# A change to a kernel

A Trainium2 kernel in raw Bass. Each change is traced through the code before it is run; then its result is given, and at the end why.

## The inputs

From the reference program:

~~~python
D_MODEL = 1024
BATCH = 1
SEQ = 256
DEPTH = 2
MEM_LEN = 256
N_EVEN = (DEPTH + 1) // 2
N_ODD = DEPTH // 2
MIX_WIDTH = D_MODEL
A_WIDTH = MIX_WIDTH // 2
A_CONV = 3
B_WIDTH = MIX_WIDTH - A_WIDTH
POOL_WINDOWS = (2, 4, 8, 16)
B_GROUP = B_WIDTH // len(POOL_WINDOWS)
IN_COLS = 3 * A_WIDTH + B_WIDTH
C_CONV = 31
XATTN_HEADS = 4
XATTN_HEAD_DIM = D_MODEL // XATTN_HEADS
D_FF = ((8 * D_MODEL // 3 + 255) // 256) * 256
N_EXPERTS = 8
TOP_K = 2
D_FF_EXPERT = 7 * D_MODEL // 2
EPS = 1e-6
HEAD_DIM = 64
ROPE_DIM = HEAD_DIM // 4
ROPE_THETA = 500000.0
NORM_EPS = 1e-6
NEG_INF = -1e30
FORCE_SCORE = 1e6
MOBA_HEADS = D_MODEL // (2 * HEAD_DIM)
MOBA_BLOCK = 256
MOBA_TOPK = 3
MOBA_QCHUNK = 32
DIFF_HEADS = D_MODEL // (4 * HEAD_DIM)
DIFF_VDIM = 2 * HEAD_DIM
DIFF_QCHUNK = 128
MOBA_W = MOBA_HEADS * HEAD_DIM
DIFF_QK_W = DIFF_HEADS * 2 * HEAD_DIM
DIFF_V_W = DIFF_HEADS * DIFF_VDIM
EVEN_IN = 3 * MOBA_W + 2 * DIFF_QK_W + DIFF_V_W
EVEN_MIX = MOBA_W + DIFF_V_W
def setup_inputs(seed=0):
    out = dict(first_inputs(seed))
    for name, value in second_inputs(seed + 1).items():
        if name != "x":
            out[name + "_2"] = value
    return out
def setup_inputs(seed=0):
    import zlib
    import numpy as np
    out = dict(_drawn_inputs(seed))
    spreads = {}
    factors = {'ev_pool_scale': 3.487,
     'od_ln_g': 2.895,
     'od_ln_b': 3.144,
     'xa_norm': 8.0,
     'xa_norm_mem': 3.671,
     'norm1_g_2': 8.0,
     'norm2_g_2': 4.464,
     'final_g_2': 8.281,
     'ev_lambda_2': 8.0,
     'ev_subln_g_2': 8.0,
     'od_cmp_pos_2': 5.312,
     'od_cmp_b1_2': 52.304,
     'od_cmp_b2_2': 64.0,
     'moe_bg_2': 8.0,
     'moe_be_2': 8.0}
    for name, (base, spread) in spreads.items():
        noise = np.random.default_rng([zlib.crc32(name.encode()), seed]).standard_normal(out[name].shape)
        drawn = base * np.exp(spread * noise) if base else spread * noise
        out[name] = jnp.asarray(drawn.astype(out[name].dtype))
    for name, factor in factors.items():
        out[name] = (out[name] * factor).astype(out[name].dtype)
    return out
~~~

## The kernel

This version passes the check below. Parts that the changes do not touch are left out, as marked.

~~~python
from contextlib import ExitStack
import concourse.bass as bass
import numpy as np
from concourse import mybir
F32 = mybir.dt.float32
I32 = mybir.dt.int32
BF16 = mybir.dt.bfloat16
ALU = mybir.AluOpType
ACT = mybir.ActivationFunctionType
AX = mybir.AxisListType
P = 128
T = 256
TC = T // P
D = 1024
KD = D // P
# ... lines 16 to 22 left out
E1, E1_FF = 8, 3584
# ... lines 24 to 27 left out
CMP_L, CMP_S, CMP_F = 32, 16, 256
NCMP = (T - CMP_L) // CMP_S + 1
# ... lines 30 to 33 left out
WBLK = 512
SLOT = KD * WBLK
HSTEP = 512
HC = HSTEP // P
CONST = {}
def _lay(**parts):
    at = 0
# ... lines 41 to 47 left out
TOP = 2
CAPS = [min(T, TOP * T // (i + 1) + 1 & ~1) for i in range(E1)]
# ... lines 50 to 52 left out
        at, n = CONST[name]
# ... lines 54 to 119 left out
        self.b, self.n, self.freed, self.before = b, n, freed, before
class Block:
    def __init__(self, slot, landed, loads):
        self.slot, self.landed, self.loads = slot, landed, loads
        self.release = None
class Stage:
    pass
def stacked_blocks_kernel(nc, A, consts_dram, counts_dram, slots_dram, out):
    with ExitStack() as ctx:
# ... lines 129 to 134 left out
        xn = sb("xn", [P, KD, T])
        memT = sb("memT", [P, KD, T])
        z = sb("z", [P, 16, T])
        kT = sb("kT", [P, KD, T])
        vtok = sb("vtok", [P, TC, D])
        sq = sb("sq", [P, KD, T])
# ... lines 141 to 164 left out
        order = sb("order", [1, E1], I32)
# ... lines 166 to 175 left out
        hid = att[:, 0:2 * HC * T].rearrange("p (n j t) -> p n j t", n=2, j=HC)
        sg = att[:, 8 * T:10 * T].rearrange("p (n t) -> p n t", n=2)
# ... lines 178 to 185 left out
        rows = sq.rearrange("p a t -> p (a t)")[:, 0:ROW_TILES * P].rearrange("p (n d) -> p n d", n=ROW_TILES)
        counts = kT[:, 0:4, :]
        pool_w = vtok.rearrange("p c d -> p (c d)")[:, 0:4 * P].rearrange("p (g d) -> p g d", g=4)
        memn = sq
        xn_tok = vtok
# ... lines 191 to 198 stand in the diff
        load_rank = kT[:, 7, 32:32 + E1]
        slot = kT[:, 7, 64:64 + TC * E1].rearrange("p (c e) -> p c e", c=TC)
        weight = kT[:, 7, 96:96 + TC * E1].rearrange("p (c e) -> p c e", c=TC)
        order_f = kT[:, 7, 128:128 + E1]
# ... lines 203 to 209 stand in the diff
            at, n = CONST[name]
            return const[:, at:at + n]
        def col(name, k, n=1):
            at = ROW_AT[name] + k
            return cols[:, at:at + n]
# ... lines 215 to 218 left out
        bank_full = [sem(f"bank_full{b}") for b in range(8)]
        bank_free = [sem(f"bank_free{b}") for b in range(8)]
        tokens_landed = sem("tokens_landed")
# ... lines 222 to 225 left out
        h_ready = sem("h_ready")
# ... lines 227 to 235 left out
        sg_ready = sem("sg_ready")
        hid_ready = sem("hid_ready")
        hid_used = sem("hid_used")
        ada_ready = sem("ada_ready")
# ... lines 240 to 251 left out
        xtok_ready = sem("xtok_ready")
        gather_ready = sem("gather_ready")
        gathered = sem("gathered")
        y_ready = sem("y_ready")
        scatter_ready = sem("scatter_ready")
# ... lines 257 to 269 left out
        tally = {}
        free_n = [0] * 8
        last_fill = [None] * 8
        def fill(b, freed=None):
            bank_n[b] += 1
            if freed is None:
                free_n[b] += 1
                freed = (bank_free[b], free_n[b])
            last_fill[b] = Fill(b, bank_n[b], freed, last_fill[b])
            return last_fill[b]
        turn_at = [0]
        def fill_turn(freed=None):
            turn_at[0] = (turn_at[0] + 1) % 4
            return fill(turn_at[0], freed)
        def count(sem, n):
            at = tally.get(sem.name, 0)
            tally[sem.name] = at + n
            return at
        def counted(sem):
            return tally.get(sem.name, 0)
        blocks = []
        slot_n = [0] * SLOTS
        def block(*loads):
            s = len(blocks) % SLOTS
            slot_n[s] += len(loads)
            b = Block(s, 16 * slot_n[s], loads)
            blocks.append(b)
            return b
# ... lines 298 to 301 left out
        def col_load(W, at, n=WBLK, to=0):
            src = W[:, at:at + n].rearrange("(k p) n -> p k n", p=P)
            return lambda b: (kblk(b)[:, :, to:to + n], src)
        def row_load(W, at, n=WBLK, to=0):
            src = W[at:at + n, :].rearrange("(k p) n -> p k n", p=P)
# ... lines 307 to 331 left out
        def norm(h_at, to_xn=True):
            st = Stage()
            st.h = h_at
            st.sq = count(sq_ready, 4)
            st.var = count(var_ready, 1)
            st.xn = count(xn_ready, KD) if to_xn else None
            st.fill = fill_turn((var_ready, st.var + 1))
# ... lines 339 to 347 stand in the diff
            n_sg = 0
            for s in range(n_steps):
                x = Stage()
# ... lines 351 to 379 stand in the diff
            count(sg_ready, n_sg), count(hid_used, n_steps)
            return st
        turn_fills = [fill_turn((h_ready, count(h_ready, 1) + 1)) for _ in range(8)]
        col_fills = [fill_turn((cols_ready, i + 1)) for i in range(2)]
# ... lines 384 to 432 left out
        def ffn_load(s, n):
            gu, at = A["ev_ffn_gu"][0], s * HSTEP
            return [col_load(gu, at, n)], [col_load(gu, D_FF + at, n)]
        def y_fills():
# ... lines 437 to 443 stand in the diff
        pw1 = Stage()
        pw1.units = []
        for i in range(4):
            b = block(col_load(A["od_pw1_w"][0], i * T, T), col_load(A["od_pw1_w"][0], D + i * T, T, T))
            fs = [fill_turn((glu_ready, 2 * i + 2)), fill_turn((sg_ready, count(sg_ready, 2) + 2))]
            pw1.units += [(b, u, fs[u]) for u in range(2)]
            b.release = (bank_full[fs[1].b], fs[1].n)
        pw1.sg = counted(sg_ready) - KD
# ... lines 452 to 454 left out
        conv.sq, conv.root = count(sq_ready, 4), count(var_ready, 1)
# ... lines 456 to 459 left out
        norm_moe = norm(cross1.out.end)
        route1 = Stage()
        route1.fill = fill_turn()
# ... lines 463 to 504 stand in the diff
            st = Stage()
            st.l = l
            st.norm = norm(h_at)
            st.route = Stage()
# ... lines 509 to 511 left out
            st.route.bfills = [fill_turn((comb_ready, count(comb_ready, 1) + 1)) for _ in range(E2 // 2)]
            def pair(W, s):
                return [(lambda e, j: lambda b: (kblk(b)[:, :, j * E2_FF:(j + 1) * E2_FF],
                                                 W[l, e].rearrange("(k p) n -> p k n", p=P)))(2 * s + j, j)
# ... lines 516 to 522 stand in the diff
            return st
        W2 = A["ev_w_in_2"][0]
        ev2 = Stage()
        ev2.norm = norm(counted(h_ready))
# ... lines 527 to 559 left out
        ev2.sq, ev2.root = count(sq_ready, 2), count(var_ready, DIFF_H)
# ... lines 561 to 571 left out
        b.release = (bank_full[fs[1].b], fs[1].n)
        od2.kc, od2.vc = Stage(), Stage()
        od2.kc.units, od2.vc.units = [(b, 0, fs[0])], [(b, 1, fs[1])]
# ... lines 575 to 635 left out
        for name, n, t in ROWS:
            src, r0 = vector_rows(name), ROW_AT[name] % P
# ... lines 638 to 661 left out
        block_ = ctx.enter_context(nc.Block())
        @block_.sync
        def _(sp):
# ... lines 665 to 685 stand in the diff
        @block_.gpsimd
        def _(pool):
            nc.gpsimd.memset(ones[:], 1.0).then_inc(ones_set, 1)
            nc.gpsimd.memset(zeros[:], 0.0).then_inc(ones_set, 1)
            n = 0
            for i in range(CONV_POOL):
# ... lines 692 to 697 left out
                for j in range(1, C_CONV):
# ... lines 699 to 702 left out
                    last = nc.gpsimd.tensor_tensor(y, y, conv_tmp[:, i, :], ALU.add)
                    last.then_inc(pool_step if j < C_CONV - 1 else conv_ready, 1)
# ... lines 705 to 708 left out
        def _(pe):
            def open_bank(f):
                if f.before is not None:
                    pe.wait_ge(*f.before.freed)
                return PSB[f.b]
            def landed(b):
                pe.wait_ge(slot_landed[b.slot], b.landed)
# ... lines 716 to 751 left out
            def pe_attention(st):
# ... lines 753 to 769 left out
                def values(j):
# ... lines 771 to 780 left out
                    if j.last:
                        mm.then_inc(bank_full[j.o_fill.b], 1)
# ... lines 783 to 797 left out
            def pe_cross(st, own_kv):
                pe_norm(st.norm)
                if own_kv:
                    pe_memory_kv(st.kv)
                pe_linear(st.q, xn, normed(st.norm))
# ... lines 803 to 809 stand in the diff
                    ps = open_bank(f)
# ... lines 811 to 817 stand in the diff
                landed(x.down)
                if weighted:
                    pe.wait_ge(hid_ready, st.hid + x.at + x.n)
                else:
                    for f in x.units:
                        pe.wait_ge(*f.freed)
                for j in range(x.n):
                    for m in range(KD):
                        mm = nc.tensor.matmul(PSB[st.y[m // 2].b][:, m % 2 * T:(m % 2 + 1) * T],
# ... lines 827 to 864 stand in the diff
                        for u, (u0, w) in enumerate(st.tiles):
                            mm = nc.tensor.matmul(ps[:, k % 2 * T:(k % 2 + 1) * T], y_slot[0:w, u, k * P:(k + 1) * P],
                                                  scatter[0:w, u, :], start=u == 0, stop=u == len(st.tiles) - 1)
                    mm.then_inc(bank_full[f.b], 1)
# ... lines 869 to 873 left out
            def close_y(st):
                for f in st.y:
                    nc.tensor.matmul(PSB[f.b], zeros[:, 0:P], zeros[:], start=False, stop=True,
                                     skip_group_check=True).then_inc(bank_full[f.b], 1)
            def ada_sums(adas):
                for a in adas:
                    pe.wait_ge(ada_ready, a.n + 1)
                    ps = open_bank(a.fill)
                    for j in range(WBLK // P):
                        mm = nc.tensor.matmul(ps[:, j:j + 1], ada_acc(a.i)[:, j * P:(j + 1) * P], ones[:, 0:1],
                                              start=True, stop=True)
                    mm.then_inc(bank_full[a.fill.b], 1)
            def pe_route(st, W, n, bias=None):
# ... lines 887 to 893 left out
                mm.then_inc(bank_full[st.fill.b], 1)
# ... lines 895 to 969 left out
            sums(conv.var, sq, lambda k: pe.wait_ge(sq_ready, conv.sq + k // 2 + 1) if k % 2 == 0 else None)
# ... lines 971 to 975 left out
            for i, f in enumerate(xtok_fills):
# ... lines 977 to 980 left out
                mm.then_inc(bank_full[f.b], 1)
# ... lines 982 to 989 left out
            mm.then_inc(bank_full[route1.sort_fill.b], 1)
            pe.wait_ge(sort_ready, 1)
            pe_spread(route1.bfills[:E1 // 2], weight)
# ... lines 993 to 1011 stand in the diff
            pe_linear(r[0], xn, normed(ev2.norm))
            pe_linear(r[1], xn, None)
            rotate(r[0], 0)
            pe_token_linear(ev2.va, xn)
# ... lines 1016 to 1023 left out
            nc.tensor.matmul(ps[:, 0:2], ones[0:1, :], lam[0:1, 6:8], start=True, stop=True)\
                .then_inc(bank_full[ev2.lam_fill.b], 1)
# ... lines 1026 to 1028 left out
            for i, f in enumerate(ev2.sub_fills):
                pe.wait_ge(sq_ready, ev2.sq + i // 2 + 1)
                ps = open_bank(f)
                nc.tensor.matmul(ps[:, 0:T], ones[:], sq[:, i, :], start=True, stop=True).then_inc(bank_full[f.b], 1)
# ... lines 1033 to 1108 left out
        def _(act):
            def full(f):
                act.wait_ge(bank_full[f.b], f.n)
                return PSB[f.b]
# ... lines 1113 to 1134 left out
            def act_attention(st):
                def exps(j):
                    act.wait_ge(score_ready, st.score + j.i + 1)
                    p = p_att[:, j.i % PBUF]
                    for c in range(TC):
                        ins = nc.scalar.activation(p[:, c, 0:j.W], p[:, c, 0:j.W], ACT.Exp,
                                                   bias=mx[:, j.i % PBUF, c:c + 1], accum_out=den[:, j.i % PBUF, c:c + 1])
                    ins.then_inc(exp_ready, 1)
# ... lines 1143 to 1149 left out
                def output(j):
                    if j.last:
                        ps = full(j.o_fill)
                        src, dst = j.evac
# ... lines 1154 to 1156 left out
                        nc.scalar.copy(dst, ps).then_inc(mix_ready, 1)
# ... lines 1158 to 1170 left out
            def act_cross(st, own_kv):
                normalise(st.norm)
                if own_kv:
# ... lines 1174 to 1188 stand in the diff
                    nc.scalar.copy(z[:, 2 * u:2 * u + 2, :], full(f).rearrange("p (c t) -> p c t", c=2))\
                        .then_inc(comb_ready, 1)
            def act_route(st, *parts):
                act.wait_ge(route_step, st.step + 1)
                for v in parts:
                    ins = nc.scalar.activation(v, v, ACT.Exp)
                ins.then_inc(route_step, 1)
# ... lines 1196 to 1200 left out
            act.dma_start(x_tok, A["x"][0].rearrange("(c p) d -> p c d", p=P)).then_inc(tokens_landed, 16)
            act.dma_start(const[:], consts_dram).then_inc(const_landed, 16)
            act.dma_start(m_tok, A["mem"][0].rearrange("(c p) d -> p c d", p=P)).then_inc(tokens_landed, 16)
            for dst, src in SMALL:
                act.dma_start(dst, src).then_inc(small_landed, 16)
            for i, f in enumerate(col_fills):
                full(f)
                for t in range(4 * i, min(4 * i + 4, ROW_TILES)):
                    n = ROW_FILL[t]
                    ins = nc.scalar.copy(cols[:, t * P:t * P + n], PSB[f.b][:, t % 4 * P:t % 4 * P + n])
                ins.then_inc(cols_ready, 1)
# ... lines 1212 to 1214 left out
            act.wait_ge(xn_ready, norm_ev.xn + KD)
            squares(norm_mem, memT)
            copy_units(ev_in, pairs(z))
            for i, f in enumerate(pool_fills):
                full(f)
                for g in range(2 * i, 2 * i + 2):
                    ins = nc.scalar.activation(mixed[:, 4 + g, :], PSB[f.b][:, g % 2 * T:(g % 2 + 1) * T], ACT.Identity,
                                               scale=col("ev_pool_scale", g))
                ins.then_inc(pooled_out, 1)
# ... lines 1224 to 1228 left out
            for i in range(4):
# ... lines 1230 to 1233 left out
                for c in range(2):
                    nc.scalar.activation(sg[:, c, :], PSB[f.b][:, c * T:(c + 1) * T], ACT.Sigmoid,
                                         bias=col("od_pw1_b", KD + 2 * i + c)).then_inc(sg_ready, 1)
# ... lines 1237 to 1248 left out
            act.dma_start(slot_const, slots_dram).then_inc(slots_landed, 16)
            act_route(route1, flat(0, TC, E1))
            for i, f in enumerate(xtok_fills):
# ... lines 1252 to 1265 stand in the diff
            nc.scalar.activation(lam[0:1, 4:6], lam[0:1, 2:4], ACT.Exp).then_inc(lam_step, 1)
            r = ev2.ropes
            copy_units(r[0], pairs(z))
# ... lines 1269 to 1285 left out
            for i, st in enumerate(od2.kv):
# ... lines 1287 to 1289 left out
                for b, c, f in st.vu:
                    nc.scalar.copy(vtok[:, c, i * KW:(i + 1) * KW], full(f)[:, 0:KW]).then_inc(proj_ready, 1)
# ... lines 1292 to 1294 left out
            for i, st in enumerate(od2.kv):
                for u, f in enumerate(st.dup_fills):
                    nc.scalar.copy(kT[:, 4 * i + 2 * u:4 * i + 2 * u + 2, :],
                                   full(f).rearrange("p (c t) -> p c t", c=2)).then_inc(dup_ready, 1)
# ... lines 1299 to 1321 left out
        def _(dve):
# ... lines 1323 to 1331 left out
            def full(f):
                dve.wait_ge(bank_full[f.b], f.n)
                return PSB[f.b]
# ... lines 1335 to 1387 left out
            def dve_attention(st):
                def scores(j):
# ... lines 1390 to 1393 left out
                    if j.mask is None:
                        ins = nc.vector.tensor_scalar(p, ps, j.scale, None, ALU.mult)
                    else:
                        ins = nc.vector.scalar_tensor_tensor(p, ps, j.scale, j.mask, ALU.mult, ALU.add)
                    ins.then_inc(bank_free[j.s_fill.b], 1)
# ... lines 1399 to 1402 left out
                def probs(j):
# ... lines 1404 to 1409 left out
                    for c in range(TC):
                        ins = nc.vector.tensor_scalar(p[:, c, :], p[:, c, :], d[:, c:c + 1], None, ALU.mult)
                    ins.then_inc(prob_ready, 1)
# ... lines 1413 to 1423 left out
            def dve_cross(st, own_kv):
                normalise(st.norm, vec("xa_norm", st.l * KD))
                if own_kv:
                    norm_memory(st.l)
# ... lines 1428 to 1434 stand in the diff
                    dve.wait_ge(*st.before)
# ... lines 1436 to 1451 stand in the diff
                    ins = nc.vector.scalar_tensor_tensor(scatter[0:w, u, :], z[0:w, E1 + st.i, :], token_no[0:w, u:u + 1],
                                                         z[0:w, st.i, :], ALU.is_equal, ALU.mult)
                ins.then_inc(scatter_ready, 1)
            def add_scattered(st):
                dve.wait_ge(h_ready, st.h)
                for i, f in enumerate(st.out):
                    hp = h[:, 2 * i:2 * i + 2, :]
                    nc.vector.tensor_tensor(hp, full(f).rearrange("p (c t) -> p c t", c=2), hp, ALU.add)\
                        .then_inc(h_ready, 1)
            def ada_columns(adas):
                for a in adas:
                    l, b = a.i // ADA_BLOCKS, a.i % ADA_BLOCKS
                    c0 = b * (WBLK // P)
                    nc.vector.tensor_tensor(mod[:, l].rearrange("p m k -> p (m k)")[:, c0:c0 + 4], full(a.fill)[:, 0:4],
                                            col("ada_b_2", l * 6 * KD + c0, 4), ALU.add)\
                        .then_inc(bank_free[a.fill.b], 1)
            def ada_sum(adas):
                for a in adas:
                    dve.wait_ge(slot_landed[a.block.slot], a.block.landed)
                    w, y = kblk(a.block), ada_acc(a.i)
                    chain(nc.vector.tensor_scalar(y, w[:, 0, :], cs[:, 0:1], None, ALU.mult))
                    for k in range(1, KD):
                        ins = nc.vector.scalar_tensor_tensor(y, w[:, k, :], cs[:, k:k + 1], y, ALU.mult, ALU.add)
                        if k < KD - 1:
                            chain(ins)
                    ins.then_inc(ada_ready, 1)
            def ada_step(x):
                ada_columns(x.ada)
                for a in x.ada:
                    freed(a.fill)
                ada_sum(x.ada_in)
# ... lines 1483 to 1504 left out
            def dve_route1(st):
                f = st.fill
                v = logit[:, :, 0:E1]
                nc.vector.tensor_copy(v, full(f)[:, 0:TC * E1].rearrange("p (c n) -> p c n", c=TC))\
                    .then_inc(bank_free[f.b], 1)
# ... lines 1510 to 1518 left out
                nc.vector.tensor_copy(kT[:, 7, 0:(TC + 1) * E1], full(f)[:, 0:(TC + 1) * E1]).then_inc(bank_free[f.b], 1)
# ... lines 1520 to 1528 left out
                nc.vector.tensor_copy(order[:], order_f[0:1, :]).then_inc(order_ready, 1)
                chain(nc.vector.scalar_tensor_tensor(slot_of, slot_of, 1.0, rank, ALU.add, ALU.mult))
                for src, dst in ((slot_of, slot), (comb[:, :, 0:E1], weight)):
                    for c in range(TC):
                        chain(nc.vector.tensor_tensor(prod, is_ith, src[:, c, :].unsqueeze(1).to_broadcast([P, E1, E1]),
                                                      ALU.mult))
# ... lines 1535 to 1541 stand in the diff
                src = full(f)[:, 0:TC * n].rearrange("p (c n) -> p c n", c=TC)
                gl, el = logit[:, :, 0:EG], logit[:, :, EG:n]
                nc.vector.tensor_copy(logit[:], src).then_inc(bank_free[f.b], 1)
                freed(f)
# ... lines 1546 to 1638 left out
            def convolve(chunks, j0, j1):
                for j in range(j0, j1):
                    for k in chunks:
# ... lines 1642 to 1644 left out
                        else:
                            after(tap[k])
                            ins = nc.vector.scalar_tensor_tensor(y, x, w, y, ALU.mult, ALU.add)
# ... lines 1648 to 1653 left out
            for i in range(4):
                f = pw1.units[2 * i][2]
                full(f)
                for c in range(2):
                    k = 2 * i + c
                    dve.wait_ge(sg_ready, pw1.sg + k + 1)
# ... lines 1660 to 1672 left out
            nc.vector.tensor_scalar(rstd, full(f)[:, 0:T], 1.0 / D, None, ALU.mult).then_inc(bank_free[f.b], 1)
# ... lines 1674 to 1682 left out
                                               ALU.mult, ALU.mult).then_inc(centred, 1)
            add_chunks([f for b, u, f in pw2.units], vec("od_pw2_b"), ALU.add)
            dve_cross(cross1, False)
# ... lines 1686 to 1707 stand in the diff
            prod = sq[0:1, 0, 0:2 * HD].rearrange("p (i d) -> p i d", i=2)
            chain(nc.vector.tensor_tensor(prod, lamrow[0:1, 0:4:2, :], lamrow[0:1, 1:4:2, :], ALU.mult))
            nc.vector.tensor_reduce(lam[0:1, 2:4], prod, AX.X, ALU.add).then_inc(lam_step, 1)
            dve.wait_ge(lam_step, 2)
            for i in range(2):
                last = step(nc.vector.tensor_tensor(lam[0:1, 6 + i:7 + i], lam[0:1, 5:6], lam[0:1, 4:5], ALU.subtract))
# ... lines 1714 to 1718 left out
            nc.vector.tensor_copy(lam[:, 0:2], full(f)[:, 0:2]).then_inc(bank_free[f.b], 1)
# ... lines 1720 to 1738 left out
            for i, pos in enumerate(("pos_k", "pos_v")):
                for o in range(2):
                    half, other = slice(o * HD, (o + 1) * HD), slice((1 - o) * HD, (2 - o) * HD)
                    step(nc.vector.memset(cmp_blk[i][other, :, o], 0.0))
                    for c in range(2):
                        src = z[half, 8 + 2 * i + c, :].rearrange("p (n b) -> p b n", b=CMP_S)
                        for a in range(2):
                            ls = slice(a * CMP_S, (a + 1) * CMP_S)
                            ins = nc.vector.tensor_tensor(
# ... lines 1748 to 1782 left out
~~~

## The check

Each version is built for the chip and then run in the instruction-level simulator with its race detector on. The run must end, and the outputs must be finite and agree with the reference within bounds. A version can fail by a data race, a semaphore race, a deadlock, NaN or inf, wrong values, a read of memory that it has not written, or a refusal by the build. The simulator fills memory that was never written with NaN and refuses most reads of bytes that still belong to an earlier tile. The race detector takes semaphore waits and drains, with what follows from them, as order. Queue order serves between TensorE's matmuls and transposes, except in the row-tile case below; on another engine it does not order a compute instruction's write after an earlier compute instruction's read, whatever the distance. It also counts as data races, when nothing orders them, two engines on one PSUM bank and 32-partition quadrant, reads included; two matmuls from different row tiles of one tiling mode into one bank and quadrant; and two Pool instructions in which different Q7 cores both read or both write the same 16 partitions, the cores being counted from each operand's start partition. A wait on an engine's compute instruction covers its earlier compute instructions. Most reads of SBUF or PSUM bytes last written under another tensor's name are refused, padding included.

## Change 1, to the kernel above

~~~diff
--- before.py
+++ after.py
@@ -191,8 +191,11 @@
         y_slot = memT.rearrange("p k t -> p (k t)").rearrange("p (u d) -> p u d", u=TC)
         slot_const = kT.rearrange("p k t -> p (k t)")[:, 0:SLOT_CONST]
         slot_no, earlier, token_no = (slot_const[:, 0:T], slot_const[:, T:T + P], slot_const[:, T + P:])
-        gather = kT[:, 2:4, :]
+        gather = (kT[:, 2:4, :],
+                  kT[:, 6, :].rearrange("p (c n) -> p c n", c=TC))
         scatter = kT[:, 4:6, :]
+        x_small = sq.rearrange("p k t -> p (k t)")[:, 2 * WBLK:2 * WBLK + KD * CAPS[E1 // 2]].rearrange(
+            "p (k n) -> p k n", k=KD)
         sort = kT[:, 6, :].rearrange("p (i e) -> p i e", e=E1)
         slot_of = kT[:, 7, 0:TC * E1].rearrange("p (c e) -> p c e", c=TC)
         n_tokens = kT[:, 7, TC * E1:TC * E1 + E1]
@@ -203,7 +206,7 @@
         def flat(i, g, n):
             return rt[:, i].rearrange("p c n -> p (c n)")[:, 0:g * n].rearrange("p (g n) -> p g n", g=g)
         def ada_acc(i):
-            return sq.rearrange("p k t -> p (k t)")[:, i % 4 * WBLK:(i % 4 + 1) * WBLK]
+            return sq.rearrange("p k t -> p (k t)")[:, i % 2 * WBLK:(i % 2 + 1) * WBLK]
         mixed = xn
         PSB = [ctx.enter_context(nc.psum_tensor(f"bank{b}", [P, 512], F32))[:] for b in range(8)]
         def con(name):
@@ -339,9 +342,21 @@
             return st
         ADA_BLOCKS = 6 * D // WBLK
         ada_made, ada_left = [0], []
-        def ffn_steps(n_hidden, gate_up, down, n_ada=0, after_first=None):
+        def ada_block():
+            a = Stage()
+            a.i = ada_made[0]
+            a.block = block(col_load(A["ada_w_2"][a.i // ADA_BLOCKS], a.i % ADA_BLOCKS * WBLK))
+            a.n = count(ada_ready, 1)
+            a.block.release = (ada_ready, a.n + 1)
+            ada_made[0] += 1
+            return a
+        def ada_turn(x, a, next_fill):
+            x.ada, x.ada_in = list(ada_left), [a] if a else []
+            for given in x.ada:
+                given.fill = next_fill()
+            ada_left[:] = x.ada_in
+        def ffn_steps(n_hidden, gate_up, down, n_ada=0):
             st = Stage()
-            st.width = T
             n_steps = -(-n_hidden // HSTEP)
             st.steps = []
             st.sg, st.used = counted(sg_ready), counted(hid_used)
@@ -351,29 +366,15 @@
                 x.n = min(HSTEP, n_hidden - s * HSTEP) // P
                 g, u = gate_up(s, x.n * P)
                 x.gate, x.up = block(*g), block(*u)
-                if s < n_ada:
-                    a = Stage()
-                    a.i = ada_made[0]
-                    a.block = block(col_load(A["ada_w_2"][a.i // ADA_BLOCKS], a.i % ADA_BLOCKS * WBLK))
-                    ada_made[0] += 1
+                a = ada_block() if s < n_ada else None
                 x.down = block(*down(s, x.n * P))
                 x.units = [fill_turn() for _ in range(x.n)]
                 x.at = n_sg
                 n_sg += x.n
-                if s == 0 and after_first is not None:
-                    after_first()
                 f = x.units[-1]
                 x.gate.release = x.up.release = (bank_full[f.b], f.n)
                 x.used = x.down.release = (hid_used, st.used + s + 1)
-                x.ada, x.ada_in = list(ada_left), []
-                for given in x.ada:
-                    given.fill = fill_turn()
-                ada_left.clear()
-                if s < n_ada:
-                    a.n = count(ada_ready, 1)
-                    a.block.release = (ada_ready, a.n + 1)
-                    x.ada_in.append(a)
-                    ada_left.append(a)
+                ada_turn(x, a, fill_turn)
                 st.steps.append(x)
             st.n_steps, st.n_units = n_steps, n_sg
             st.before = (hid_used, st.used) if st.used else None
@@ -437,7 +438,7 @@
             return [fill(4 + i, (h_ready, count(h_ready, 1) + 1)) for i in range(4)]
         ffn = ffn_steps(D_FF, ffn_load, lambda s, n: [row_load(A["ev_ffn_down"][0], s * HSTEP, n)],
                         n_ada=D_FF // HSTEP)
-        ffn.units = [f for x in ffn.steps for f in x.units]
+        ffn.units = [(f, T) for x in ffn.steps for f in x.units]
         ffn.y = y_fills()
         ffn.h = counted(h_ready)
         norm_od = norm(ffn.h)
@@ -463,42 +464,64 @@
         route1.n, route1.comb = count(route_ready, 1), counted(comb_ready)
         route1.step = count(route_step, 2)
         gu1, dn1 = A["od_moe_gu"][0], A["od_moe_down"][0]
-        moe1_first = len(blocks)
         def moe_col(at):
             return lambda b: lambda e: (kblk(b), gu1[e, :, at:at + WBLK].rearrange("(k p) n -> p k n", p=P))
         def moe_row(at):
             return lambda b: lambda e: (rblk(b), dn1[e, at:at + WBLK, :].rearrange("(k p) n -> p k n", p=P))
-        def four_fills(sem):
-            return [fill_turn((sem, count(sem, 1) + 1)) for _ in range(4)]
-        xtok_fills = four_fills(xtok_ready)
+        xtok_fills = [fill_turn((xtok_ready, count(xtok_ready, 1) + 1)) for _ in range(4)]
         route1.sort_fill = fill_turn()
         route1.bfills = [fill_turn((comb_ready, count(comb_ready, 1) + 1)) for _ in range(E1)]
-        moe1 = []
-        gather_fills = four_fills(gathered)
-        for i, cap in enumerate(CAPS):
-            prev = moe1[-1] if moe1 else None
+        pair_at = [0]
+        def fill_pair(freed=None):
+            pair_at[0] = 1 - pair_at[0]
+            return fill(pair_at[0], freed)
+        def four_fills(sem):
+            return [fill_pair((sem, count(sem, 1) + 1)) for _ in range(4)]
+        def sorted_expert(i, turn):
+            st = Stage()
+            st.i, st.turn, st.width = i, turn, CAPS[i]
+            st.x, st.take = (xn, x_small)[turn % 2], gather[turn % 2]
+            st.tiles = [(u * P, min(P, CAPS[i] - u * P)) for u in range(-(-CAPS[i] // P))]
+            return st
+        def add_fills(st):
+            st.h = counted(h_ready)
+            st.out = four_fills(h_ready)
+        N1 = E1_FF // HSTEP
+        moe1 = [sorted_expert((n // 2, E1 - 1 - n // 2)[n % 2], n) for n in range(E1)]
+        assert all(len(st.tiles) == 1 for st in moe1[1::2])
+        moe1_steps, moe1_blocks, moe1_hid = [], [], counted(hid_used)
+        for st in moe1[:2]:
+            st.gather = four_fills(gathered)
+        for pair in range(E1 // 2):
             first_block = len(blocks)
-            def scatter_fills(prev=prev):
-                if prev is not None:
-                    prev.h = counted(h_ready)
-                    prev.out = four_fills(h_ready)
-            st = ffn_steps(E1_FF, lambda s, n: ([moe_col(s * HSTEP)], [moe_col(E1_FF + s * HSTEP)]),
-                           lambda s, n: [moe_row(s * HSTEP)], after_first=scatter_fills,
-                           n_ada=min(E1_FF // HSTEP, 2 * ADA_BLOCKS - ada_made[0]))
-            st.i, st.width, st.gather, st.blocks = i, cap, gather_fills, (first_block, len(blocks))
-            st.tiles = [(u * P, min(P, cap - u * P)) for u in range(-(-cap // P))]
-            st.y = [fill(4 + n, (y_ready, count(y_ready, 1) + 1)) for n in range(2 * len(st.tiles))]
-            last, f = st.steps[-1], st.y[-1]
-            last.used = last.down.release = (bank_full[f.b], f.n)
-            tally[hid_used.name] -= 1
-            if prev is not None:
-                st.before = prev.steps[-1].used
-            gather_fills = four_fills(gathered) if i + 1 < E1 else None
-            moe1.append(st)
-        moe1_units = [f for st in moe1 for x in st.steps for f in x.units]
-        moe1[-1].h = counted(h_ready)
-        moe1[-1].out = four_fills(h_ready)
-        moe1_last = len(blocks)
+            for s in range(N1):
+                for st in moe1[2 * pair:2 * pair + 2]:
+                    x = Stage()
+                    x.st, x.n, x.first, x.last = st, HC, s == 0, s == N1 - 1
+                    x.gate, x.up = block(moe_col(s * HSTEP)), block(moe_col(E1_FF + s * HSTEP))
+                    a = ada_block() if st.turn % 2 == 0 and ada_made[0] < 2 * ADA_BLOCKS else None
+                    x.down = block(moe_row(s * HSTEP))
+                    x.gate.expert = x.up.expert = x.down.expert = st.turn % 2
+                    x.at = count(sg_ready, HC)
+                    x.units = [fill_pair() for _ in range(HC)]
+                    if x.last and st.turn + 2 < E1:
+                        moe1[st.turn + 2].gather = four_fills(gathered)
+                    ada_turn(x, a, fill_pair)
+                    if x.first:
+                        st.y = [fill((4, 2)[st.turn % 2] + n, (y_ready, count(y_ready, 1) + 1))
+                                for n in range(2 * len(st.tiles))]
+                        if pair:
+                            add_fills(moe1[st.turn - 2])
+                    f = x.units[-1]
+                    x.gate.release = x.up.release = (bank_full[f.b], f.n)
+                    f = st.y[-1]
+                    x.used = x.down.release = (bank_full[f.b], f.n) if x.last else (hid_used, count(hid_used, 1) + 1)
+                    moe1_steps.append(x)
+            moe1_blocks.append((first_block, len(blocks)))
+        for st in moe1[-2:]:
+            add_fills(st)
+        moe1_units = [(f, x.st.width) for x in moe1_steps for f in x.units]
+        moe1_first, moe1_last = moe1_blocks[0][0], moe1_blocks[-1][1]
         final1 = norm(counted(h_ready), False)
         count(h_ready, 4)
         def experts(l, h_at):
@@ -516,7 +539,7 @@
                         for j in range(2)]
             st.ffn = ffn_steps(E2 * E2_FF, lambda s, n: (pair(A["moe_w_gate_2"], s), pair(A["moe_w_up_2"], s)),
                                lambda s, n: [row_load(A["moe_w_down_2"][l].rearrange("e f d -> (e f) d"), s * HSTEP)])
-            st.ffn.units = [f for x in st.ffn.steps for f in x.units]
+            st.ffn.units = [(f, T) for x in st.ffn.steps for f in x.units]
             st.ffn.hid = count(hid_ready, len(st.ffn.units))
             st.ffn.y = y_fills()
             st.h = counted(h_ready)
@@ -665,21 +688,23 @@
             def free_slot(i):
                 if i >= SLOTS:
                     sp.wait_ge(*blocks[i - SLOTS].release)
-            def load(i, expert=None):
+            def load(i, experts_of_pair=None):
                 b = blocks[i]
                 for l in b.loads:
                     place = l(b)
-                    dst, src = place if isinstance(place, tuple) else place(expert)
+                    dst, src = place if isinstance(place, tuple) else place(experts_of_pair[b.expert])
                     sp.dma_start(dst, src).then_inc(slot_landed[b.slot], 16)
+            sp.wait_ge(tokens_landed, 32)
             for i in range(moe1_first):
                 free_slot(i)
                 load(i)
             sp.wait_ge(order_ready, 1)
-            for st in moe1:
-                expert = sp.value_load(order[0:1, st.i:st.i + 1], min_val=0, max_val=E1 - 1)
-                for i in range(*st.blocks):
+            for pair, its_blocks in enumerate(moe1_blocks):
+                experts_of_pair = [sp.value_load(order[0:1, st.i:st.i + 1], min_val=0, max_val=E1 - 1)
+                                   for st in moe1[2 * pair:2 * pair + 2]]
+                for i in range(*its_blocks):
                     free_slot(i)
-                    load(i, expert)
+                    load(i, experts_of_pair)
             for i in range(moe1_last, len(blocks)):
                 free_slot(i)
                 load(i)
@@ -803,7 +828,7 @@
                 pe.wait_ge(proj_ready, st.q.end)
                 pe_attention(st.att)
                 pe_linear(st.out, mixed, lambda k: pe.wait_ge(mix_ready, st.att.mix + k // 2 + 1))
-            def gate_up(x, w=T):
+            def gate_up(x, src=xn, w=T):
                 landed(x.gate)
                 landed(x.up)
                 for j, f in enumerate(x.units):
@@ -811,7 +836,7 @@
                     for half, b in ((0, x.gate), (1, x.up)):
                         for k in range(KD):
                             mm = nc.tensor.matmul(ps[:, half * T:half * T + w], kblk(b)[:, k, j * P:(j + 1) * P],
-                                                  xn[:, k, 0:w], start=k == 0, stop=k == KD - 1)
+                                                  src[:, k, 0:w], start=k == 0, stop=k == KD - 1)
                     mm.then_inc(bank_full[f.b], 1)
             def down(st, s, weighted):
                 x = st.steps[s]
@@ -827,38 +852,39 @@
                                               rblk(x.down)[:, j, m * P:(m + 1) * P], hid[:, s % 2, j, :],
                                               start=False, stop=False, skip_group_check=True)
                 mm.then_inc(hid_used, 1)
-            def slot_down(st, s):
-                x = st.steps[s]
+            def slot_down(n):
+                x = moe1_steps[n]
+                st = x.st
                 landed(x.down)
                 for f in x.units:
                     pe.wait_ge(*f.freed)
-                first, last = s == 0, s == st.n_steps - 1
-                if first:
+                if x.first:
                     for f in st.y:
                         open_bank(f)
                 for j in range(x.n):
+                    ends = x.last and j == x.n - 1
                     for u, (u0, w) in enumerate(st.tiles):
                         for half in range(2):
                             f = st.y[2 * u + half]
-                            mm = nc.tensor.matmul(PSB[f.b][0:w, :], hid[:, s % 2, j, u0:u0 + w],
+                            mm = nc.tensor.matmul(PSB[f.b][0:w, :], hid[:, n % 2, j, u0:u0 + w],
                                                   rblk(x.down)[:, j, half * 512:(half + 1) * 512],
-                                                  start=first and j == 0, stop=last and j == x.n - 1)
-                            if last and j == x.n - 1:
+                                                  start=x.first and j == 0, stop=ends)
+                            if ends:
                                 mm.then_inc(bank_full[f.b], 1)
-                if not last:
+                if not x.last:
                     mm.then_inc(hid_used, 1)
             def gather_tokens(st):
-                pe.wait_ge(gather_ready, st.i + 1)
+                pe.wait_ge(gather_ready, st.turn + 1)
                 for i, f in enumerate(st.gather):
                     ps = open_bank(f)
                     for k in range(2 * i, 2 * i + 2):
                         for c in range(TC):
                             mm = nc.tensor.matmul(ps[:, k % 2 * T:k % 2 * T + st.width], xn_tok[:, c, k * P:(k + 1) * P],
-                                                  gather[:, c, 0:st.width], start=c == 0, stop=c == TC - 1)
+                                                  st.take[:, c, 0:st.width], start=c == 0, stop=c == TC - 1)
                     mm.then_inc(bank_full[f.b], 1)
             def scatter_slots(st):
                 pe.wait_ge(*st.y[-1].freed)
-                pe.wait_ge(scatter_ready, st.i + 1)
+                pe.wait_ge(scatter_ready, st.turn + 1)
                 for i, f in enumerate(st.out):
                     ps = open_bank(f)
                     for k in range(2 * i, 2 * i + 2):
@@ -993,19 +1019,22 @@
             pe_spread(route1.bfills[E1 // 2:], slot)
             pe.wait_ge(xtok_ready, 4)
             gather_tokens(moe1[0])
-            for st in moe1:
-                pe.wait_ge(*st.gather[-1].freed)
-                for s, x in enumerate(st.steps):
-                    gate_up(x, st.width)
-                    if s == 0 and st.i:
-                        scatter_slots(moe1[st.i - 1])
-                    ada_sums(x.ada)
-                    if s == st.n_steps - 1 and st.i + 1 < E1:
-                        gather_tokens(moe1[st.i + 1])
-                    if s:
-                        slot_down(st, s - 1)
-                slot_down(st, st.n_steps - 1)
-            scatter_slots(moe1[-1])
+            gather_tokens(moe1[1])
+            for n, x in enumerate(moe1_steps):
+                st = x.st
+                if x.first:
+                    pe.wait_ge(*st.gather[-1].freed)
+                gate_up(x, st.x, st.width)
+                if x.last and st.turn + 2 < E1:
+                    gather_tokens(moe1[st.turn + 2])
+                ada_sums(x.ada)
+                if n:
+                    slot_down(n - 1)
+                if x.first and st.turn >= 2:
+                    scatter_slots(moe1[st.turn - 2])
+            slot_down(len(moe1_steps) - 1)
+            for st in moe1[-2:]:
+                scatter_slots(st)
             pe_norm(final1)
             pe_norm(ev2.norm)
             r = ev2.ropes
@@ -1174,15 +1203,16 @@
                     act_memory_kv(st.kv)
                 copy_units(st.q, pairs(z))
                 act_attention(st.att)
-            def act_gates(units, first=0, last=None, w=T):
+            def act_gates(units, first=0, last=None):
                 for i in range(first, len(units) if last is None else last):
-                    ps = full(units[i])
+                    f, w = units[i]
+                    ps = full(f)
                     if i >= 2:
-                        act.wait_ge(*units[i - 2].freed)
+                        act.wait_ge(*units[i - 2][0].freed)
                     nc.scalar.activation(sg[:, i % 2, 0:w], ps[:, 0:w], ACT.Silu).then_inc(sg_ready, 1)
             def act_gathered(st):
                 for i, f in enumerate(st.gather):
-                    nc.scalar.copy(xn[:, 2 * i:2 * i + 2, 0:st.width],
+                    nc.scalar.copy(st.x[:, 2 * i:2 * i + 2, 0:st.width],
                                    full(f).rearrange("p (c t) -> p c t", c=2)[:, :, 0:st.width]).then_inc(gathered, 1)
             def act_spread(st):
                 for u, f in enumerate(st.bfills):
@@ -1252,14 +1282,24 @@
                 nc.scalar.copy(xn_tok[:, i // 2, i % 2 * 512:(i % 2 + 1) * 512], full(f)).then_inc(xtok_ready, 1)
             act_spread(route1)
             act_gathered(moe1[0])
-            for st in moe1:
-                act_gates(moe1_units, st.i * st.n_units, (st.i + 1) * st.n_units, st.width)
-                if st.i + 1 < E1:
-                    act_gathered(moe1[st.i + 1])
+            act_gathered(moe1[1])
+            def act_y(st):
+                if st.turn:
+                    full(moe1[st.turn - 1].out[-1])
                 for u, (u0, w) in enumerate(st.tiles):
                     for half in range(2):
                         nc.scalar.copy(y_slot[0:w, u, half * 512:(half + 1) * 512], full(st.y[2 * u + half])[0:w, :])\
                             .then_inc(y_ready, 1)
+            for n, x in enumerate(moe1_steps):
+                st = x.st
+                act_gates(moe1_units, n * HC, (n + 1) * HC)
+                if x.last and st.turn + 2 < E1:
+                    act_gathered(moe1[st.turn + 2])
+                if x.last and st.turn % 2:
+                    act_y(moe1[st.turn - 1])
+                if x.first and st.turn >= 2 and st.turn % 2 == 0:
+                    act_y(moe1[st.turn - 1])
+            act_y(moe1[-1])
             normalise(final1)
             normalise(ev2.norm)
             act.wait_ge(lam_step, 1)
@@ -1428,7 +1468,7 @@
                 dve_attention(st.att)
                 add_units(st.out)
             def gated(st, s, expert=None):
-                x, w = st.steps[s], st.width
+                x = st.steps[s]
                 if s >= 2:
                     dve.wait_ge(*st.steps[s - 2].used)
                 elif st.before is not None:
@@ -1436,16 +1476,27 @@
                 for j, f in enumerate(x.units):
                     ps = full(f)
                     dve.wait_ge(sg_ready, st.sg + x.at + j + 1)
-                    hj = hid[:, s % 2, j, 0:w]
-                    nc.vector.tensor_tensor(hj, sg[:, (x.at + j) % 2, 0:w], ps[:, T:T + w], ALU.mult)\
+                    hj = hid[:, s % 2, j, :]
+                    nc.vector.tensor_tensor(hj, sg[:, (x.at + j) % 2, :], ps[:, T:2 * T], ALU.mult)\
                         .then_inc(bank_free[f.b], 1)
                     if expert is not None:
                         freed(f)
                         nc.vector.tensor_tensor(hj, hj, expert(s, j), ALU.mult).then_inc(hid_ready, 1)
-            def take_slots(i):
+            def gated_slots(n):
+                x, w = moe1_steps[n], moe1_steps[n].st.width
+                if n >= 2:
+                    dve.wait_ge(*moe1_steps[n - 2].used)
+                else:
+                    dve.wait_ge(hid_used, moe1_hid)
+                for j, f in enumerate(x.units):
+                    ps = full(f)
+                    dve.wait_ge(sg_ready, x.at + j + 1)
+                    nc.vector.tensor_tensor(hid[:, n % 2, j, 0:w], sg[:, j % 2, 0:w], ps[:, T:T + w], ALU.mult)\
+                        .then_inc(bank_free[f.b], 1)
+            def take_slots(st):
                 for c in range(TC):
-                    ins = nc.vector.tensor_scalar(gather[:, c, 0:CAPS[i]], slot_no[:, 0:CAPS[i]], slot[:, c, i:i + 1],
-                                                  None, ALU.is_equal)
+                    ins = nc.vector.tensor_scalar(st.take[:, c, 0:st.width], slot_no[:, 0:st.width],
+                                                  slot[:, c, st.i:st.i + 1], None, ALU.is_equal)
                 ins.then_inc(gather_ready, 1)
             def weigh_slots(st):
                 for u, (u0, w) in enumerate(st.tiles):
@@ -1535,7 +1586,8 @@
                         chain(nc.vector.tensor_reduce(dst[:, c, :], prod, AX.X, ALU.add))
                 nc.vector.tensor_scalar(slot, slot, -1.0, None, ALU.add).then_inc(sort_ready, 1)
                 dve.wait_ge(sort_ready, 1)
-                take_slots(0)
+                take_slots(moe1[0])
+                take_slots(moe1[1])
             def dve_route2(st):
                 f = st.fill
                 n = EG + E2
@@ -1686,22 +1738,27 @@
             normalise(norm_moe, vec("od_norm_moe"))
             dve_route1(route1)
             dve.wait_ge(comb_ready, route1.comb + E1)
-            for st in moe1:
-                gated(st, 0)
-                if st.i:
-                    add_scattered(moe1[st.i - 1])
-                weigh_slots(st)
-                if st.i + 1 < E1:
-                    take_slots(st.i + 1)
-                ada_step(st.steps[0])
-                for s in range(1, st.n_steps):
-                    gated(st, s)
-                    ada_step(st.steps[s])
+            for n, x in enumerate(moe1_steps):
+                st = x.st
+                gated_slots(n)
+                ada_step(x)
+                if x.first and st.turn % 2 == 0:
+                    if st.turn:
+                        add_scattered(moe1[st.turn - 2])
+                        weigh_slots(moe1[st.turn - 1])
+                elif x.first:
+                    if st.turn >= 2:
+                        add_scattered(moe1[st.turn - 2])
+                    weigh_slots(moe1[st.turn - 1])
+                    for after_next in moe1[st.turn + 1:st.turn + 3]:
+                        take_slots(after_next)
             for l in range(2):
                 for w, name in enumerate(("norm1_g_2", "norm2_g_2")):
                     last = step(nc.vector.scalar_tensor_tensor(scol[:, l, w, :], mod[:, l, 1 + 3 * w, :], 1.0,
                                                                col(name, l * KD, KD), ALU.add, ALU.mult))
             after(last)
+            add_scattered(moe1[-2])
+            weigh_slots(moe1[-1])
             add_scattered(moe1[-1])
             normalise(final1, vec("final_norm"), to=h)
             normalise(ev2.norm, lambda k: scol[:, 0, 0, k:k + 1], lambda k: mod[:, 0, 0, k:k + 1])
~~~

### Trace

1. Diff order.
- `gather` becomes a pair (kT rows 2:4, row 6); `x_small` is placed in sq; `ada_acc` goes from four 512-float slots to two.
- `ada_block`/`ada_turn` are factored out; `after_first` and `st.width` leave `ffn_steps`; units become `(f, T)` pairs.
- moe1 runs eight experts as four interleaved pairs: `fill_pair` on banks 0 and 1, y on 4..7 or 2..3, 56 steps.
- SP waits `tokens_landed` 32, then loads two expert numbers per pair.
- PE `gate_up`, `slot_down`, `gather_tokens`, `scatter_slots` and the loop change; ACT gets `act_y`; DVE gets `gated_slots`, `take_slots(st)` and a new loop order.

2. Sizes. `512//(i+1)+1 & ~1` gives CAPS 256, 256, 170, 128, 102, 86, 74, 64. Turns take experts 0,7,1,6,2,5,3,4. Odd turns have widths 64, 74, 86, 102: one tile each, so the assert holds. x_small spans floats 1024 to 1024+8*102 = 1840 of sq's 2048; `ada_acc` ends at 1024. gather[1] is 2x128 in row 6, widest use 102. slot and weight are in row 7, scatter in rows 4:6, `slot_const` is 386 floats in rows 0 and 1. Nothing overlaps except `sort` in row 6.

3. Does gather[1] overwrite a live `sort`? DVE writes it at the end of `dve_route1`, after `full(f)` of the sort fill (so PE's matmul has finished), after chained instructions, and after `dve.wait_ge(sort_ready, 1)`, which covers earlier DVE instructions. Closed.

4. Does x_small overwrite a live sq? ACT writes after PE's `gather_tokens(moe1[1])`, which waits `gather_ready` 2, signalled by DVE behind its routing work. PE's norm matmuls on sq precede that fill, and ACT's squares are its own and were awaited through them. Closed. Bytes written under sq are read under sq.

5. Two ada slots. `ffn_steps` makes 2816//512 = 5 sums and the sixth step takes the leftover. moe1 makes 19 at even n, through n=36; n=37 takes the last. Before `ada_sum(i)`, DVE has run `ada_columns` with `full(a.fill)` for i-1, so PE has read i-2, which owns the same slot. Closed.

6. Does the fill count on banks 0/1 match issue order? Builder per step: four units, four gathers if last, ada, then out if first. PE: `gate_up`, `gather_tokens`, `ada_sums`, `slot_down(n-1)`, `scatter_slots`. Same order. `bank_free` is raised by DVE for units and then ada; gathers use `gathered`, outs use `h_ready`. h counts are assigned for turns 0..5, then 6 and 7; DVE adds in that order. y fills have banks 4..7 and 2..3 alone during moe1; turn 1's first `open_bank` on 2 and 3 waits the earlier fill's `freed`.

7. First trips. n=0: PE waits gather(0), fills units into xn's product; DVE waits `hid_used` at `moe1_hid`, the ffn total. n=1..6 keep `hid[:, n%2]` behind `moe1_steps[n-2].used`. n=7 is turn 1 first: PE reads x_small after its gather is freed. DVE then runs `weigh_slots(moe1[0])`, take(2) and take(3). Both gather buffers were read by PE before unit 0 filled, which DVE has waited. Hence n=7 is safe.

8. Pair boundary. n=12 is turn 0 last: PE does gate_up(12), gather(2) (`gather_ready` 3 was given at n=7), and ACT copies to xn after those matmuls. n=13 does the same with x_small and gather(3). PE then runs slot_down(12), which raises y banks 4..7. ACT's `act_y(moe1[0])` comes after gathered(3), and PE's gather banks need only ACT's copies and DVE's unit releases, so no cycle. n=14: slot_down(13), then scatter(0): y_ready 4 from `act_y(0)`, scatter_ready 1 from n=7. DVE adds turn 0 after gated_slots(14), whose `used` for 12 is y's last full bank.

9. y_slot has one buffer for two experts. Can ACT's `act_y(1)` at n=14 overtake scatter(0)? `full(moe1[st.turn - 1].out[-1])` waits PE's last scatter matmul. Does that wait deadlock? scatter(0) needs out banks freed by `add_scattered(0)` on DVE, which needs gates(14); ACT issues those before `act_y(1)`. No cycle.

10. n=21: scatter(1) needs scatter_ready 2, from `weigh_slots(moe1[1])` at n=14 behind `add_scattered(0)`; that add waited all outs, so `scatter` was free. DVE adds 1, weighs 2, takes 4 and 5, PE's gathers 2 and 3 being long past. At n=27 `act_y(2)` waits out of turn 1, filled at n=21.

11. End: n=49 adds 5 and weighs 6; n=55 ACT does `act_y(6)`. PE slot_down(55), scatter(6), scatter(7). DVE adds 6, weighs 7, adds 7, each meeting its counterpart. ACT's `act_y(7)` waits out of 6. Turn 6 is one tile, so it uses only banks 4 and 5. y_ready is counted by turn and raised by turn. Later writes to z wait on the norm of h, beyond weigh(7).

12. sg and hid_used. `x.at = count(sg_ready, HC)` is absolute, and `j % 2` equals ACT's `i % 2` as HC is 4. ACT waits `units[i - 2][0].freed`. The last step of a turn takes no `hid_used` count and PE raises none there; later stages take `counted(hid_used)` consistently.

13. SP. SLOTS is left out. Ada blocks yield tuples, so `b.expert` is not asked of them. Eight value loads remain eight. Two ACT token loads give `tokens_landed` 32; none of the printed ACT lines makes those loads wait on SP.

14. Engines: PSUM is touched by PE, ACT and DVE only, and the changed matmuls' outputs start at partition 0, in `slot_down` with w at most 128. PE's two gate halves finish one group before the next starts.

15. Forecast: the riskiest new access is ACT's `y_slot` write between paired experts, closed by `full(moe1[st.turn - 1].out[-1])`; next is x_small in sq, closed by the gather fills. No fault was found in the printed lines; the left-out route and slot lines keep a small risk.

Verdict before the run: it passes the check (chance of passing: 88 in 100).

### Result

The version passed the check.

## Why change 1 passed

A near version deadlocked:

~~~text
DeadlockException: Deadlock detected!
simulate(): machine quiescent with 39 timeline(s) still parked — deadlock:
  core 0 I-12892: parked on SemWait { wait: SyncWait { sync_type: semaphore, id: 108, ant_name: Some("bank_full1"), wait_mode: sem_ge_imm, wait_value: Some(81), wait_reg: None }, receive_overhead_ns: 4 }
  core 0 I-15744: parked on SemWait { wait: SyncWait { sync_type: semaphore, id: 107, ant_name: Some("bank_full0"), wait_mode: sem_ge_imm, wait_value: Some(80), wait_reg: None }, receive_overhead_ns: 7 }
[cut]
~~~

From that version to this one:

~~~diff
--- before.py
+++ after.py
@@ -1742,4 +1742,5 @@
                 st = x.st
                 gated_slots(n)
+                ada_step(x)
                 if x.first and st.turn % 2 == 0:
                     if st.turn:
@@ -1752,5 +1753,4 @@
                     for after_next in moe1[st.turn + 1:st.turn + 3]:
                         take_slots(after_next)
-                ada_step(x)
             for l in range(2):
                 for w, name in enumerate(("norm1_g_2", "norm2_g_2")):
~~~

The tightest spot is bank reuse where an ada sum and a scatter share a step. `ada_turn` hands each sum to the next step, so the first such step is n=15 (turn 3's first). There PE issues `ada_sums(x.ada)` and only then `scatter_slots(moe1[st.turn - 2])`, all on banks 0 and 1. Counting `fill_pair` calls, the ada fill is the 92nd, on bank 0, and the four out fills are the 93rd to 96th. The second out fill, on bank 0, cannot open until the ada fill is freed, and only `ada_columns` on DVE frees it. `ada_step(x)` right after `gated_slots(n)` does this before `add_scattered` waits for the outs.

The near version put `ada_step(x)` last. DVE then waits in `add_scattered(moe1[1])` for the second out, while PE waits for the ada bank that DVE has not freed. The wait for `bank_full0` at 80 is likely that DVE wait. The one for `bank_full1` at 81 is likely ACT at the next step's first unit, the 97th fill; the message names no engines, and the base counts rest on left-out lines. At n=14 `x.ada` is empty, so that step does not block.

The rule comes from the code: a fill opens only after `f.before.freed`. On the chip: not run.

The trace in hindsight. The forecast was right. Steps 6 and 9 carry it, but neither tests the ada fill against the out fills of one step, the near version's fault. Step 6 gives PE's order and "then ada" for DVE without placing `ada_step` before `add_scattered`.

False steps:
- Step 7: "n=7 is turn 1 first"; the pair interleaves, so it is n=1. "n=1..6" behind `moe1_steps[n-2].used" is also false: n=1 waits on `moe1_hid`.
- Step 8: "given at n=7"; n=1. The same for `scatter_ready` 1.
- Step 10: "n=21: scatter(1)" and "filled at n=21"; n=15.
- Step 11: "n=49 adds 5"; n=43.

Step 2's 386 floats and step 13's look-ahead rest on left-out lines. The pass settles the doubts on ordering in the simulator only.

To carry over. When fills of several kinds rotate through the same few PSUM banks, list them in TensorE's issue order for one step where all kinds occur, and check that the freeing engine releases each before it waits on a later fill of the same bank.
